# A change to a kernel

A Trainium2 kernel in raw Bass. Each change is traced through the code before it is run; then its result is given, and at the end why.

## The inputs

From the reference program:

~~~python
D_MODEL = 1024
BATCH = 1
SEQ = 128
DEPTH = 2
DEC_BATCH = 1
DEC_SEQ = 512
PAST_LEN = 128
GRID_W = 64
N_HEADS = 16
N_KV_HEADS = 4
HEAD_DIM = 64
GROUP = N_HEADS // N_KV_HEADS
Q_W = N_HEADS * HEAD_DIM
KV_W = N_KV_HEADS * HEAD_DIM
CONV_W = D_MODEL // 2
CONV_K = 3
IN_W = Q_W + 2 * KV_W + 3 * CONV_W + 2 * D_MODEL
N_EXPERTS = 16
EC_FACTOR = 2
D_EXPERT = 1024
Q_BLOCK = 128
AXIS_DIM = HEAD_DIM // 2
ROPE_THETA = 10000.0
EPS = 1e-6
kernel_name = "hybrid_conv_gqa_ec_diffusion_step"
_drawn_inputs = setup_inputs
def setup_inputs(seed: int = 0) -> dict:
    key = jax.random.key(seed)
    ks = jax.random.split(key, 24)
    f32 = jnp.float32
    nrm = lambda k, s, sc: (jax.random.normal(k, s, f32) * sc)
    return {
        'x_prompt': nrm(ks[0], (BATCH, SEQ, D_MODEL), 1.0),
        'x_sample': nrm(ks[1], (DEC_BATCH, DEC_SEQ, D_MODEL), 1.0),
        'cache_k': nrm(ks[2], (DEC_BATCH, DEPTH, PAST_LEN, N_KV_HEADS, HEAD_DIM), 1.0),
        'cache_v': nrm(ks[3], (DEC_BATCH, DEPTH, PAST_LEN, N_KV_HEADS, HEAD_DIM), 1.0),
        'c': nrm(ks[4], (DEC_BATCH, D_MODEL), 1.0),
        'c_ctx': nrm(ks[5], (D_MODEL,), 1.0),
        'w_mod': nrm(ks[6], (DEPTH, D_MODEL, 6 * D_MODEL), 0.5 * D_MODEL ** -0.5),
        'b_mod': nrm(ks[7], (DEPTH, 6 * D_MODEL), 0.02),
        'norm1': 1.0 + nrm(ks[8], (DEPTH, D_MODEL), 0.02),
        'norm2': 1.0 + nrm(ks[9], (DEPTH, D_MODEL), 0.02),
        'w_in': nrm(ks[10], (DEPTH, D_MODEL, IN_W), D_MODEL ** -0.5),
        'q_norm': 1.0 + nrm(ks[11], (DEPTH, HEAD_DIM), 0.02),
        'k_norm': 1.0 + nrm(ks[12], (DEPTH, HEAD_DIM), 0.02),
        'conv_w': nrm(ks[13], (DEPTH, CONV_K, CONV_W), CONV_K ** -0.5),
        'w_conv_out': nrm(ks[14], (DEPTH, CONV_W, D_MODEL), CONV_W ** -0.5),
        'w_attn_out': nrm(ks[15], (DEPTH, Q_W, D_MODEL), Q_W ** -0.5),
        'w_o': nrm(ks[16], (DEPTH, D_MODEL, D_MODEL), D_MODEL ** -0.5),
        'w_router': nrm(ks[17], (DEPTH, D_MODEL, N_EXPERTS), D_MODEL ** -0.5),
        'w_gate': nrm(ks[18], (DEPTH, N_EXPERTS, D_MODEL, D_EXPERT), D_MODEL ** -0.5),
        'w_up': nrm(ks[19], (DEPTH, N_EXPERTS, D_MODEL, D_EXPERT), D_MODEL ** -0.5),
        'w_down': nrm(ks[20], (DEPTH, N_EXPERTS, D_EXPERT, D_MODEL), D_EXPERT ** -0.5),
        'final_norm': 1.0 + nrm(ks[21], (D_MODEL,), 0.02),
    }
def setup_inputs(seed=0):
    import zlib
    import numpy as np
    out = dict(_drawn_inputs(seed))
    spreads = {}
    factors = {'cache_k': 8.0,
     'cache_v': 7.39,
     'norm1': 2.803,
     'norm2': 6.439,
     'q_norm': 8.0,
     'k_norm': 3.068,
     'final_norm': 2.751}
    for name, (base, spread) in spreads.items():
        noise = np.random.default_rng([zlib.crc32(name.encode()), seed]).standard_normal(out[name].shape)
        drawn = base * np.exp(spread * noise) if base else spread * noise
        out[name] = __import__('jax').numpy.asarray(drawn.astype(out[name].dtype))
    for name, factor in factors.items():
        out[name] = (out[name] * factor).astype(out[name].dtype)
    return out
~~~

## The kernel

This version passes the check below. Parts that the changes do not touch are left out, as marked.

~~~python
from contextlib import ExitStack, contextmanager
import numpy as np
import concourse.bass as bass
from concourse import mybir
F32 = mybir.dt.float32
F32R = mybir.dt.float32r
ALU = mybir.AluOpType
ACT = mybir.ActivationFunctionType
AX = mybir.AxisListType
ds = bass.ds
P = 128
D = 1024
KT = D // P
DEPTH = 2
LAT, CTX = 512, 128
T = LAT + CTX
NT = T // P
LT = LAT // P
H, KV, HD = 16, 4, 64
GRID_W = 64
QW, KVW, CW = H * HD, KV * HD, D // 2
E = 16
DE = 1024
CAP_L = 2 * LAT // E
CAP_C = 2 * CTX // E
SL = CAP_L + CAP_C
# ... lines 27 to 31 left out
UW = 256
# ... lines 33 to 38 left out
U_Q, U_K, U_V, U_CONV, U_GATE, U_GT, U_AO, U_WO = 0, 4, 5, 6, 12, 20, 24, 28
UNITS = 32
# ... lines 41 to 50 left out
SIDES = 22
PIECES = [(w, b, kh) for b in range(2) for w in range(2) for kh in range(2)] + [(2, b, kh) for kh in range(2) for b in range(2)]
ITEMS = NT * H
class Signal:
    def __init__(self, sem, per_layer, before=0):
        self.sem, self.per_layer, self.before = sem, per_layer, before
    def at(self, layer, n):
        return layer * self.per_layer + (self.before + n)
# ... lines 59 to 80 left out
def build(nc, x_prompt, x_sample, cache_k, cache_v, c, c_ctx, w_mod, b_mod, norm1, norm2, w_in, q_norm,
# ... lines 82 to 84 left out
    with ctx:
        KB = 1024
        B0 = 16640
        def at(name, shape, dt, off):
            return nc.alloc_sbuf_tensor_at(name, shape, dt, offset=B0 + off)
# ... lines 90 to 101 left out
        ident = small("ident", [P, P])
# ... lines 103 to 115 left out
        A2 = small("A2", [P, KT, 2])
# ... lines 117 to 133 left out
        vals = small("vals", [SL, 2])
        minus_half = small("minus_half", [P, 1])
        ring = [at(f"ring{s}", [P, KH, 512], F32, (44 + 8 * s) * KB) for s in range(RING)]
        ring_lo = [at(f"ring_lo{s}", [P, KH, 512], F32R, (44 + 8 * s) * KB) for s in range(RING)]
# ... lines 138 to 143 stand in the diff
        hTlo = at("hTlo", [P, KT, T], F32R, 187 * KB)
        oThi = at("oThi", [P, KT, T], F32R, 167 * KB)
# ... lines 146 to 171 left out
        ot = at("ot", [P, D], F32, 54 * KB)
        qs = [at(f"qs{s}", [P, 4, P], F32R, (163 + 2 * s) * KB) for s in range(2)]
# ... lines 174 to 180 stand in the diff
        hidhi = at("hidhi", [P, KT, SL], F32R, 25 * KB)
        xhi = at("xhi", [P, KT, 2, SL], F32R, 124 * KB)
        xg_lat = at("xg_lat", [P, D], F32, 161 * KB)
        xg_ctx = at("xg_ctx", [2 * CAP_C, D], F32, 136 * KB)
        hid = [at(f"hid{s}", [SL, 512], F32, (129 + 2 * s) * KB) for s in range(2)]
        hidlo = at("hidlo", [P, KT, SL], F32R, 133 * KB)
        yhi = at("yhi", [SL, 2, D], F32R, 136 * KB)
        ym = at("ym", [SL, 2, D], F32, 144 * KB)
        ylo = at("ylo", [SL, 2, D], F32R, 144 * KB)
        S = at("S", [P, NT, 2, SL], F32R, 152 * KB)
# ... lines 191 to 200 left out
        tp = [bank(0, 2), bank(2, 2)]
# ... lines 202 to 226 left out
        def sig(name, per_layer, before=0):
            return Signal(sem(name), per_layer, before)
# ... lines 229 to 235 stand in the diff
        pool_split_lo = sig("pool_split_lo", len(POOL_LO) * E // 2)
# ... lines 237 to 251 left out
        unit_done = sig("unit_done", UNITS, 2)
# ... lines 253 to 256 left out
        zhi_ready = sig("zhi_ready", 2)
# ... lines 258 to 264 stand in the diff
        qt_ready = sig("qt_ready", ITEMS // 4, 1)
        qs_ready = sig("qs_ready", ITEMS // 4, 1)
        s_ready = sig("s_ready", ITEMS, 4)
        nmax_ready = sig("nmax_ready", ITEMS)
        p_ready = sig("p_ready", ITEMS, 2)
        pt_ready = sig("pt_ready", ITEMS, 2)
        pts_ready = sig("pts_ready", ITEMS, 1)
        pv_done = sig("pv_done", ITEMS, 2)
# ... lines 273 to 282 left out
        affT_ready = sig("affT_ready", 1)
# ... lines 284 to 290 stand in the diff
        side_taken = [sig(f"side_taken{s}", SIDES // 2 * E // 2, 1) for s in range(2)]
# ... lines 292 to 297 left out
        yhi_ready = sig("yhi_ready", 2 * E)
        ylo_ready = sig("ylo_ready", 2 * E)
        def f32(ap):
            return ap.bitcast(F32)
        block = ctx.enter_context(nc.Block())
        @block.sync
        def _(sp):
# ... lines 305 to 315 left out
            def mod_piece(n):
                layer, j, kh = n // 24, n % 24 // 2, n % 2
                src = w_mod[layer].rearrange("(k p) n -> p k n", p=P)
# ... lines 319 to 327 left out
            with sp.Fori(0, DEPTH) as layer:
# ... lines 329 to 335 left out
                def unit(u, b, src):
                    sp.wait_ge(wlo_ready.sem, wlo_ready.at(layer, u - 1))
                    nk = src.shape[1]
                    sp.dma_start(raw[b][:, 0:nk, :], src).then_inc(raw_loaded[b].sem, 16)
                win = w_in[one].rearrange("o (k p) n -> p (o k) n", p=P)
                wco = w_conv_out[one].rearrange("o (k p) n -> p (o k) n", p=P)
                wao = w_attn_out[one].rearrange("o (k p) n -> p (o k) n", p=P)
# ... lines 343 to 358 left out
                sp.dma_start(nk_dst, k[:, LT, :]).then_inc(kv_stored.sem, 16)
                sp.dma_start(nv_dst, v[:, LT, :]).then_inc(kv_stored.sem, 16)
                with sp.Fori(0, 2) as i:
                    for b in range(2):
                        unit(U_GT + 2 * i + b, b, win[:, :, ds(OGT + (2 * i + b) * UW, UW)])
                sp.wait_ge(wlo_ready.sem, wlo_ready.at(layer, U_AO))
                for b in range(2):
# ... lines 366 to 376 stand in the diff
                sp.wait_ge(kv_stored.sem, kv_stored.at(layer, 32))
                sp.sem_inc(waits_passed, 1)
                sp.wait_ge(x_ready.sem, x_ready.at(layer, 1))
                sp.sem_inc(waits_passed, 1)
                with sp.Fori(0, E) as e:
                    for n, (w, b, kh) in enumerate(PIECES):
                        sp.wait_ge(ring_done.sem, ring_done.at(layer, EP * e + (n + 1 - RING)))
                        src = (w_gate, w_up, w_down)[w][one][:, ds(e, 1)].rearrange("l e (k p) n -> p (l e k) n", p=P)
# ... lines 385 to 428 left out
        def _(act):
# ... lines 430 to 438 left out
            with act.Fori(0, MOD_GROUPS) as i:
                for n in range(EP):
                    act.wait_ge(ring_loaded[n % RING].sem, i * 32 + 16 * (n // RING + 1))
                    act.wait_ge(ring_done.sem, i * EP + (n + 1))
                    act.activation(ring_hi[n % HI][:, :, :], ring[n % RING][:, :, :], ACT.Copy).then_inc(ring_split_hi.sem, 1)
                    for j in {5: (0,), 7: (1,), 9: (2,), 11: (3, 4, 5)}.get(n, ()):
                        act.wait_ge(ring_done.sem, i * EP + (HI + 2 * j + 2))
                        act.wait_ge(mod_cols_done, i * 6 + (j + 1))
                        act.activation(mod_rows[j % 2][:, :], ps[0:4, 512 * (j % 2):512 * (j % 2 + 1)], ACT.Copy)                           .then_inc(mod_rows_ready, 1)
            def squares(layer, t, row):
                if t >= 2:
# ... lines 450 to 457 stand in the diff
                    act.wait_ge(unit_done.sem, unit_done.at(layer, 2 * h + (b + 1)))
# ... lines 459 to 463 left out
                act.activation(gbc[:, :, :].rearrange("p s d -> p (s d)"), bank(4, 4), ACT.Copy).then_inc(rows_taken.sem, 1)
                act.wait_ge(rows_ready.sem, rows_ready.at(layer, 2))
                act.activation(g2mix[0:64, :], ps[0:64, 2048:3072], ACT.Copy)
                act.activation(g2mix[64:SL, :], ps[64:SL, 3072:4096], ACT.Copy).then_inc(rows_taken.sem, 1)
                for t in range(NT):
                    act.wait_ge(h32_ready.sem, h32_ready.at(layer, t + 1))
                    act.activation(hThi[:, :, t * P:(t + 1) * P], hb1[t % 2][:, :, :], ACT.Copy).then_inc(hi_ready.sem, 1)
                split(0, 0)
                with act.Fori(0, 2) as i:
# ... lines 473 to 475 left out
                    take(i, 1, q[:, :, ds(i * (2 * UW) + UW, UW)])
                split(2, 1)
                take(2, 0, k[:, :, :].rearrange("p t n -> p (t n)"))
                split(3, 0)
# ... lines 480 to 493 stand in the diff
                    split(U_GATE // 2 + i, 1, KT // 2)
                    act.wait_ge(acc_taken[1].sem, acc_taken[1].at(layer, U_GATE // 2 + i))
                    take(U_GATE // 2 + i, 0, tw[:, :], ACT.Sigmoid)
                    split(U_GATE // 2 + 1 + i, 0)
                for j in range(4):
                    if j < 3:
                        if j:
                            split((U_GT + j + 1) // 2, (j + 1) % 2)
                        else:
                            split(U_GT // 2, 1)
                    take((U_GT + j) // 2, j % 2, G[:, 2 * j:2 * j + 2, :].rearrange("p a n -> p (a n)"), ACT.Sigmoid)
# ... lines 505 to 517 stand in the diff
                    act.activation(qsp[:, :, 0, :].bitcast(F32R), q[:, ds(t, 1), :].rearrange("p o (h d) -> p (o h) d", h=H), ACT.Copy).then_inc(qhi_ready.sem, 1)
                    def queries(g):
                        act.wait_ge(qt_ready.sem, qt_ready.at(layer, t * 4 + (g + 1)))
                        act.wait_ge(s_ready.sem, s_ready.at(layer, base + (4 * g - 4)))
                        act.activation(qs[g % 2][:, :, :].rearrange("p h n -> p (h n)"), qtp, ACT.Copy).then_inc(qs_ready.sem, 1)
                    queries(0)
                    act.wait_ge(o_ready.sem, o_ready.at(layer, t * 2))
                    for j in range(H):
# ... lines 526 to 528 left out
                        act.wait_ge(pt_ready.sem, pt_ready.at(layer, base + (j - 1)))
# ... lines 530 to 532 left out
                    act.activation(oThi[:, :, ds(t * P, P)], bank(0, 2).rearrange("p (k n) -> p k n", k=KT), ACT.Copy).then_inc(ohi_ready.sem, 1)
                with act.Fori(0, LT) as t:
# ... lines 535 to 543 stand in the diff
                    split(u // 2, u % 2)
                act.wait_ge(x_ready.sem, x_ready.at(layer, 1))
                for t in range(NT):
                    squares(layer, t, 1)
                for t in range(NT):
                    act.wait_ge(xn_ready.sem, xn_ready.at(layer, NT + t + 1))
                    act.activation(xnhi[:, t, :], xnb2[t % 2][:, :], ACT.Copy).then_inc(hi_ready.sem, 1)
# ... lines 551 to 553 left out
                with act.Fori(0, E // 2) as p:
                    for m in range(PP + 4):
                        for e, r in ((0, m), (1, m - EP)):
                            if r in (9, 12):
                                b = int(r == 12)
                                act.wait_ge(hidT_ready.sem, hidT_ready.at(layer, p * 4 + (2 * e + b + 1)))
                                act.activation(hidhi[:, 4 * b:4 * b + 4, :].rearrange("p a n -> p (a n)"), hidT_ps[b],
                                               ACT.Copy).then_inc(hidhi_ready.sem, 1)
                        if m < PP:
                            act.wait_ge(ring_loaded[m % RING].sem, ring_loaded[m % RING].at(layer, p * 64 + 16 * (m // RING + 1)))
                            act.wait_ge(ring_done.sem, ring_done.at(layer, p * PP + (m + 1 - HI)))
                            act.activation(ring_hi[m % HI][:, :, :], ring[m % RING][:, :, :], ACT.Copy).then_inc(ring_split_hi.sem, 1)
                        if m == 3:
                            for n in range(4):
# ... lines 568 to 583 stand in the diff
                                act.wait_ge(ring_done.sem, ring_done.at(layer, p * PP + (EP * e + 4 * b + 2)))
                                act.activation(hid[b][:, :], gate_ps[b], ACT.Silu).then_inc(silu_ready.sem, 1)
                            if r in (14, 15):
                                b = r - 14
                                act.wait_ge(ym_ready.sem, ym_ready.at(layer, p * 4 + (2 * e + b + 1)))
                                cols = slice(512 * b, 512 * (b + 1))
                                act.activation(yhi[:, e, cols], ym[:, e, cols], ACT.Copy).then_inc(yhi_ready.sem, 1)
            act.wait_ge(x_ready.sem, x_ready.at(DEPTH, 0))
            for t in range(NT):
# ... lines 593 to 599 stand in the diff
            pe.wait_ge(params_loaded, 160)
            pe.transpose(ps[:, 0:P], rowsA[:, :], ident[:, :])
            pe.transpose(ps[:, P:P + 40], rowsB[:, :], ident[0:40, 0:40]).then_inc(setup_tp, 1)
# ... lines 603 to 624 left out
            with pe.Fori(0, DEPTH) as layer:
# ... lines 626 to 680 left out
                for kt in range(6):
                    pe.wait_ge(ksplit.sem, ksplit.at(layer, kt + 1))
                    if kt >= 2:
                        pe.wait_ge(kst_ready.sem, kst_ready.at(layer, kt - 1))
# ... lines 685 to 691 stand in the diff
                def attend(t, nk, key0):
                    base = t * H
                    n = nk * P
                    pe.wait_ge(qsplit.sem, qsplit.at(layer, t + 1))
# ... lines 696 to 703 left out
                    for j in range(1, H + 4):
# ... lines 705 to 724 left out
                        if 4 <= j:
# ... lines 726 to 729 left out
                            for a in range(nk):
                                g = i // 4
                                kt = key0 // P + a
# ... lines 733 to 776 left out
                with pe.Fori(0, E // 2) as p:
                    def side_use(n):
                        pe.wait_ge(side_taken[n % 2].sem, side_taken[n % 2].at(layer, p * (SIDES // 2) + n // 2))
                        return side[n % 2]
                    pe.wait_ge(S_ready.sem, S_ready.at(layer, p + 1))
                    for n in range(4):
                        out = side_use(n)[0:(P, 2 * CAP_C)[n // 2], :]
                        cols = slice(512 * (n % 2), 512 * (n % 2 + 1))
                        tiles = (range(LT), (LT,))[n // 2]
                        for t in tiles:
                            for part in (xnhi, xnlo):
                                chosen = Sg_lat[:, t] if n < 2 else Sg_ctx[:, :, :]
# ... lines 789 to 811 stand in the diff
                            ins = pe.matmul(out[0:SL, e:e + 1], f32(S[:, t, e, :]), aff[:, t, ds(p * 2 + e, 1)],
                                            start=(t == 0), stop=(t == NT - 1))
                    ins.then_inc(side_ready.sem, 1)
                    pe.wait_ge(xlo_ready.sem, xlo_ready.at(layer, p * 2 + 2))
                    for m in range(PP):
# ... lines 817 to 834 left out
                        if r in (5, 8):
                            b = int(r == 8)
                            pe.wait_ge(hid_ready.sem, hid_ready.at(layer, p * 4 + (2 * e + b + 1)))
                            for j in range(4):
# ... lines 839 to 845 stand in the diff
                            out = side_use(12 + NT * b + t)
                            for n, (e, part) in enumerate(((0, yhi), (0, ylo), (1, yhi), (1, ylo))):
                                ins = pe.matmul(out[:, :], ST[:, e, t * P:(t + 1) * P], part[:, e, 512 * b:512 * (b + 1)],
                                                start=(n == 0), stop=(n == 3))
                            ins.then_inc(side_ready.sem, 1)
        @block.vector
        def _(dve):
# ... lines 853 to 875 left out
            with ch.layers() as layer:
# ... lines 877 to 884 left out
                B1, B2 = modl[:, 0:8, :], modl[:, 24:32, :]
# ... lines 886 to 891 left out
                def modulate(n, t, hb, A, B):
# ... lines 893 to 896 left out
                    wide = [P, KT, P]
# ... lines 898 to 905 left out
                for t in range(NT):
                    modulate(0, t, hb1, A1, B1)
                    dve.wait_ge(hi_ready.sem, hi_ready.at(layer, t + 1))
                    sl = slice(t * P, (t + 1) * P)
                    dve.tensor_tensor(hTlo[:, :, sl], hb1[t % 2][:, :, :], f32(hThi[:, :, sl]), ALU.subtract)\
# ... lines 911 to 917 stand in the diff
                def result(h, b):
                    dve.wait_ge(unit_done.sem, unit_done.at(layer, 2 * h + (b + 1)))
# ... lines 920 to 923 left out
                def head_squares(src, nh, dst):
                    dve.tensor_tensor(t1[:, 0:nh * HD], src, src, ALU.mult).then_inc(dve_chain, 1)
# ... lines 926 to 928 left out
                def head_norm(src, t, nh, r, g, tc, tn, last=False):
                    v3 = src.rearrange("p (h d) -> p h d", h=nh)
                    wide = [P, nh, HD]
# ... lines 932 to 951 left out
                def prepare(step):
                    if step == 0:
                        dve.wait_ge(acc_taken[0].sem, acc_taken[0].at(layer, 3))
                        dve.wait_ge(acc_taken[1].sem, acc_taken[1].at(layer, 3))
                        for t in range(NT):
                            head_squares(q[:, t, :], H, rq[:, t, :])
                    if step == 1:
                        for t in range(NT):
                            head_squares(k[:, t, :], KV, rk[:, t, :])
                        dve.sem_inc(ssq_ready.sem, 1)
                        dve.wait_ge(lp_loaded.sem, lp_loaded.at(layer, 48))
                        dve.tensor_scalar(gq[:, :], gq[:, :], HD ** -0.5, None, ALU.mult).then_inc(dve_chain, 1)
                        dve.wait_ge(dve_chain, ch.next())
                        for g, tc, tn in ((gq, qC, qS), (gk, kC, kS)):
                            dve.tensor_tensor(tc[:, :, :], cosT[:, :, :], g[:, :].unsqueeze(1).to_broadcast([P, LT, HD]), ALU.mult)
                            gv = g[:, :].rearrange("p (a s d) -> p a s d", a=2, s=2)
                            for t in range(LT):
                                sv = sinT[:, t, :].rearrange("p (a s d) -> p a s d", a=2, s=2)
                                tv = tn[:, t, :].rearrange("p (a s d) -> p a s d", a=2, s=2)
                                for s in range(2):
                                    ins = dve.tensor_tensor(tv[:, :, s, :], sv[:, :, s, :], gv[:, :, 1 - s, :], ALU.mult)
                            ins.then_inc(dve_chain, 1)
                            dve.wait_ge(dve_chain, ch.next())
                    if step == 2:
                        dve.wait_ge(rqk_ready.sem, rqk_ready.at(layer, 1))
                        for t in range(2):
                            head_norm(q[:, t, :], t, H, rq[:, t, :], gq, qC, qS)
                    if step == 3:
                        for t in range(2, 4):
                            head_norm(q[:, t, :], t, H, rq[:, t, :], gq, qC, qS)
                    if step == 4:
                        head_norm(q[:, LT, :], LT, H, rq[:, LT, :], gq, qC, qS)
                    if step == 5:
                        for t in range(NT):
                            head_norm(k[:, t, :], t, KV, rk[:, t, :], gk, kC, kS)
# ... lines 987 to 1002 stand in the diff
                    r = result((u + 1) // 2, (u + 1) % 2).rearrange("p (a n) -> p a n", a=2)
                    dve.tensor_tensor(ub[:, :, 1:LAT + 1], r[:, :, 0:LAT], gcs[:, :, 0:LAT], ALU.mult)
                    ins = dve.tensor_tensor(ub[:, :, LAT + 2:T + 2], r[:, :, LAT:T], gcs[:, :, LAT:T], ALU.mult)
                    ins.then_inc(acc_taken[(u + 1) % 2].sem, 1)
                    dve.wait_ge(acc_taken[(u + 1) % 2].sem, acc_taken[(u + 1) % 2].at(layer, (u + 1) // 2 + 1))
                    for tap, off in ((1, 1), (0, 0), (2, 2)):
                        for a in range(2):
                            w = colsB[:, ds(layer * 12 + (16 + 4 * tap + 2 * hf + a), 1)]
                            src, dst = ub[:, a, off:off + T + 1], cb[:, a, 1:T + 2]
                            if tap == 1:
                                ins = dve.tensor_scalar(dst, src, w, None, ALU.mult)
                            else:
# ... lines 1015 to 1025 stand in the diff
                    ins.then_inc(acc_taken[u % 2].sem, 1)
# ... lines 1027 to 1048 stand in the diff
                    dve.wait_ge(qhi_ready.sem, qhi_ready.at(layer, t + 1))
                    dve.tensor_tensor(qsp[:, :, 1, :], q[:, ds(t, 1), :].rearrange("p o (h d) -> p (o h) d", h=H),
                                      qsp[:, :, 0, :], ALU.subtract).then_inc(qsplit.sem, 1)
                    def normalise(half):
# ... lines 1053 to 1056 left out
                        dve.wait_ge(pv_done.sem, pv_done.at(layer, base + (8 * half + 8)))
# ... lines 1058 to 1062 left out
                    for j in range(H + 2):
# ... lines 1064 to 1070 left out
                        if j >= 2:
                            i = j - 2
                            dve.wait_ge(pt_ready.sem, pt_ready.at(layer, base + (i + 1)))
                            dve.wait_ge(pv_done.sem, pv_done.at(layer, base + (i - 1)))
# ... lines 1075 to 1078 left out
                    dve.tensor_tensor(oTlo[:, :, ds(t * P, P)], bank(0, 2).rearrange("p (k n) -> p k n", k=KT),
                                      f32(oThi[:, :, ds(t * P, P)]), ALU.subtract).then_inc(oT_ready.sem, 1)
# ... lines 1081 to 1090 stand in the diff
                    ins = dve.tensor_tensor(tw[:, :], result(h, b), g2, ALU.mult)
                    ins.then_inc(acc_taken[b].sem, 1)
# ... lines 1093 to 1101 left out
                for j in range(4):
                    h, b = (U_WO + j) // 2, j % 2
                    cols = slice(j * UW, (j + 1) * UW)
# ... lines 1105 to 1129 left out
                wide = [P, NT, E]
# ... lines 1131 to 1178 left out
                with ch.loop(E // 2, PAIR_STEPS) as p:
                    def side_result(n):
# ... lines 1181 to 1205 stand in the diff
                            if r in (9, 12):
                                b = int(r == 12)
                                dve.wait_ge(hidhi_ready.sem, hidhi_ready.at(layer, p * 4 + (2 * e + b + 1)))
                                hh = slice(4 * b, 4 * b + 4)
# ... lines 1210 to 1234 stand in the diff
                                kk = slice(4 * b, 4 * b + 4)
# ... lines 1236 to 1241 stand in the diff
                        src = side_result(12 + n)
                        xv = x[:, t, 512 * b:512 * (b + 1)]
                        dve.tensor_tensor(xv, xv, src, ALU.add).then_inc(side_taken[n % 2].sem, 1)
                dve.wait_ge(side_taken[1].sem, side_taken[1].at(layer, SIDES // 2 * E // 2))
                dve.sem_inc(x_ready.sem, 1)
# ... lines 1247 to 1282 left out
~~~

## The check

Each version is built for the chip and then run in the instruction-level simulator with its race detector on. The run must end, and the outputs must be finite and agree with the reference within bounds. A version can fail by a data race, a semaphore race, a deadlock, NaN or inf, wrong values, a read of memory that it has not written, or a refusal by the build. The simulator fills memory that was never written with NaN and refuses most reads of bytes that still belong to an earlier tile.

## Change 1, to the kernel above

~~~diff
--- before.py
+++ after.py
@@ -138,6 +138,7 @@
         ring_hi = [at(f"ring_hi{s}", [P, KH, 512], F32R, (92 + 8 * s) * KB) for s in range(HI)]
         mod_rows = [at(f"mod_rows{s}", [4, 512], F32, (124 + 2 * s) * KB) for s in range(2)]
         raw = [at(f"raw{s}", [P, KT, UW], F32, (44 + 8 * s) * KB) for s in range(2)]
+        raw_ao = [at(f"raw_ao{s}", [P, KT, UW], F32, (132 + 8 * s) * KB) for s in range(2)]
         whi = [at(f"whi{s}", [P, KT, UW], F32R, (60 + 8 * s) * KB) for s in range(2)]
         wlo = [at(f"wlo{s}", [P, KT, UW], F32R, (76 + 8 * s) * KB) for s in range(2)]
         hThi = at("hThi", [P, KT, T], F32R, 167 * KB)
@@ -174,7 +175,7 @@
         ck = at("ck", [P, KVW], F32, 59 * KB)
         kst = at("kst", [P, 2, KV, KEYS], F32R, 60 * KB)
         qsp = at("qsp", [P, H, 2, HD], F32, 84 * KB)
-        ksp = at("ksp", [P, 2, KV, 2, HD], F32, 49 * KB)
+        ksp = [at(f"ksp{s}", [P, 2, KV, 2, HD], F32, (44 + 4 * s) * KB) for s in range(2)]
         cv = at("cv", [P, KVW], F32, 162 * KB)
         xsel = at("xsel", [P, KT, 2, SL], F32, 20 * KB)
         xlo = at("xlo", [P, KT, 2, SL], F32R, 20 * KB)
@@ -229,7 +230,8 @@
         lp_loaded = sig("lp_loaded", 16 * 3)
         cache_loaded = sig("cache_loaded", 16 * 2)
         kv_stored = sig("kv_stored", 16 * 2)
-        raw_loaded = [sig(f"raw_loaded{s}", 16 * UNITS // 2) for s in range(2)]
+        raw_loaded = [sig(f"raw_loaded{s}", 16 * (UNITS // 2 - 1)) for s in range(2)]
+        raw_ao_loaded = [sig(f"raw_ao_loaded{s}", 16) for s in range(2)]
         ring_loaded = [sig(f"ring_loaded{s}", 16 * EU // RING, 16 * 2 * MOD_BLOCKS // RING) for s in range(RING)]
         ring_split_hi = sig("ring_split_hi", EU, 2 * MOD_BLOCKS)
         ring_split_lo = sig("ring_split_lo", len(DVE_LO) * E // 2, 2 * MOD_BLOCKS)
@@ -258,7 +260,7 @@
         z_ready = sig("z_ready", 2)
         khi_ready = sig("khi_ready", 6)
         ksplit = sig("ksplit", 6)
-        ktp_ready = sig("ktp_ready", 6, 1)
+        ktp_ready = sig("ktp_ready", 6, 2)
         kst_ready = sig("kst_ready", 6)
         qhi_ready = sig("qhi_ready", NT)
         qsplit = sig("qsplit", NT)
@@ -284,7 +286,7 @@
         slots_ready = sig("slots_ready", 1)
         slotsT_ready = sig("slotsT_ready", 1)
         S_ready = sig("S_ready", E // 2 + 1)
-        xsel_ready = sig("xsel_ready", E)
+        xsel_ready = sig("xsel_ready", E // 2)
         xhi_ready = sig("xhi_ready", E)
         xlo_ready = sig("xlo_ready", E)
         side_ready = sig("side_ready", SIDES * E // 2)
@@ -366,11 +368,13 @@
                     sp.wait_ge(acc_taken[b].sem, acc_taken[b].at(layer, U_AO // 2))
                 sp.dma_start(ck[:, :], cache_k[0][one].rearrange("l s h d -> (l s) (h d)")).then_inc(cache_loaded.sem, 16)
                 sp.dma_start(cv[:, :], cache_v[0][one].rearrange("l s h d -> (l s) (h d)")).then_inc(cache_loaded.sem, 16)
+                sp.wait_ge(qsplit.sem, qsplit.at(layer, NT))
+                for b in range(2):
+                    sp.dma_start(raw_ao[b][:, :, :], wao[:, :, b * UW:(b + 1) * UW]).then_inc(raw_ao_loaded[b].sem, 16)
                 sp.wait_ge(oT_ready.sem, oT_ready.at(layer, NT))
                 sp.sem_inc(waits_passed, 1)
-                with sp.Fori(0, 2) as i:
-                    for b in range(2):
-                        unit(U_AO + 2 * i + b, b, wao[:, :, ds((2 * i + b) * UW, UW)])
+                for b in range(2):
+                    sp.dma_start(raw[b][:, :, :], wao[:, :, (2 + b) * UW:(3 + b) * UW]).then_inc(raw_loaded[b].sem, 16)
                 with sp.Fori(0, 2) as i:
                     for b in range(2):
                         unit(U_WO + 2 * i + b, b, woo[:, :, ds((2 * i + b) * UW, UW)])
@@ -450,8 +454,12 @@
                     act.wait_ge(sq_ready.sem, sq_ready.at(layer, NT * row + t - 1))
                 act.activation(tp[t % 2], x[:, t, :], ACT.Square, accum_out=ss[:, row, t:t + 1]).then_inc(sq_ready.sem, 1)
             with act.Fori(0, DEPTH) as layer:
-                def split(h, b, nk=KT):
-                    act.wait_ge(raw_loaded[b].sem, raw_loaded[b].at(layer, (h + 1) * 16))
+                def split(h, b, nk=KT, raw=raw):
+                    if raw is raw_ao:
+                        act.wait_ge(raw_ao_loaded[b].sem, raw_ao_loaded[b].at(layer, 16))
+                    else:
+                        own = 0 if isinstance(h, int) and h > U_AO // 2 else 1
+                        act.wait_ge(raw_loaded[b].sem, raw_loaded[b].at(layer, (h + own) * 16))
                     act.wait_ge(unit_done.sem, unit_done.at(layer, 2 * h + (b - 1)))
                     act.activation(whi[b][:, 0:nk, :], raw[b][:, 0:nk, :], ACT.Copy).then_inc(whi_ready.sem, 1)
                 def take(h, b, out, func=ACT.Copy):
@@ -480,14 +488,17 @@
                 take(2, 1, v[:, :, :].rearrange("p t n -> p (t n)"))
                 for hf in range(2):
                     u = U_CONV + 3 * hf
-                    split((u + 1) // 2, (u + 1) % 2)
-                    if hf:
+                    if hf == 0:
+                        split((u + 1) // 2, (u + 1) % 2)
+                    else:
                         act.wait_ge(z_ready.sem, z_ready.at(layer, 1))
                     take(u // 2, u % 2, gcs[:, :, :].rearrange("p a n -> p (a n)"))
                     split((u + 2) // 2, (u + 2) % 2)
                     split((u + 3) // 2, (u + 3) % 2)
                     act.wait_ge(acc_taken[u % 2].sem, acc_taken[u % 2].at(layer, (u + 2) // 2 + 1))
                     act.activation(zhi[:, 2 * hf:2 * hf + 2, :], gcs[:, :, :], ACT.Copy).then_inc(zhi_ready.sem, 1)
+                    if hf == 0:
+                        split((u + 4) // 2, (u + 4) % 2)
                 act.wait_ge(qk_ready.sem, qk_ready.at(layer, 1))
                 act.sem_inc(waits_passed, 1)
                 with act.Fori(0, 4) as i:
@@ -505,13 +516,16 @@
                 act.wait_ge(unit_done.sem, unit_done.at(layer, U_AO))
                 act.wait_ge(wlo_ready.sem, wlo_ready.at(layer, U_AO))
                 act.wait_ge(cache_loaded.sem, cache_loaded.at(layer, 32))
-                for kt in range(6):
-                    src = ck[:, :] if kt == 0 else k[:, kt - 1, :]
-                    act.wait_ge(ktp_ready.sem, ktp_ready.at(layer, kt))
-                    act.activation(ksp[:, 0].bitcast(F32R), src.rearrange("p (v d) -> p v d", v=KV).unsqueeze(2).to_broadcast(
-                        [P, KV, 2, HD]), ACT.Copy).then_inc(khi_ready.sem, 1)
-                    act.wait_ge(ktp_ready.sem, ktp_ready.at(layer, kt + 1))
-                    act.activation(kst[:, :, :, kt * P:(kt + 1) * P], tp[kt % 2].rearrange("p (s v n) -> p s v n", s=2, v=KV), ACT.Copy).then_inc(kst_ready.sem, 1)
+                for kt in range(7):
+                    if kt < 6:
+                        src = ck[:, :] if kt == 0 else k[:, kt - 1, :]
+                        act.wait_ge(ktp_ready.sem, ktp_ready.at(layer, kt - 1))
+                        act.activation(ksp[kt % 2][:, 0].bitcast(F32R), src.rearrange("p (v d) -> p v d", v=KV).unsqueeze(2).to_broadcast(
+                            [P, KV, 2, HD]), ACT.Copy).then_inc(khi_ready.sem, 1)
+                    if kt:
+                        act.wait_ge(ktp_ready.sem, ktp_ready.at(layer, kt))
+                        act.activation(kst[:, :, :, (kt - 1) * P:kt * P], tp[(kt - 1) % 2].rearrange("p (s v n) -> p s v n", s=2, v=KV),
+                                       ACT.Copy).then_inc(kst_ready.sem, 1)
                 def attend(t, nk):
                     base = t * H
                     act.wait_ge(qt_ready.sem, qt_ready.at(layer, t * 4))
@@ -535,9 +549,9 @@
                     attend(t, 5)
                 attend(LT, 1)
                 act.wait_ge(oT_ready.sem, oT_ready.at(layer, NT))
-                split(U_AO // 2, 0)
+                split(U_AO // 2, 0, KT, raw_ao)
                 for j in range(4):
-                    split((U_AO + j + 1) // 2, (j + 1) % 2)
+                    split((U_AO + j + 1) // 2, (j + 1) % 2, KT, raw_ao if j == 0 else raw)
                     act.wait_ge(mrg_ready.sem, mrg_ready.at(layer, j + 1))
                     act.activation(mhi[:, 2 * j:2 * j + 2, :].rearrange("p a n -> p (a n)"), tw[:, :], ACT.Copy).then_inc(mhi_ready.sem, 1)
                 for u in range(U_WO + 1, UNITS):
@@ -568,16 +582,16 @@
                                 out = (xg_lat[:, :], xg_ctx[:, :])[n // 2][:, 512 * (n % 2):512 * (n % 2 + 1)]
                                 act.wait_ge(side_ready.sem, side_ready.at(layer, p * SIDES + (n + 1)))
                                 act.activation(out, side[n % 2][0:(P, 2 * CAP_C)[n // 2], :], ACT.Copy).then_inc(side_taken[n % 2].sem, 1)
-                            for b in range(2):
-                                act.wait_ge(xsel_ready.sem, xsel_ready.at(layer, p * 2 + (b + 1)))
-                                act.activation(xhi[:, 4 * b:4 * b + 4], xsel[:, 4 * b:4 * b + 4], ACT.Copy).then_inc(xhi_ready.sem, 1)
                             for e in range(2):
                                 for b in range(2):
-                                    n = 7 + 2 * e + b
+                                    n = 4 + 2 * e + b
                                     act.wait_ge(side_ready.sem, side_ready.at(layer, p * SIDES + (n + 1)))
                                     out = ST[:, e, 0:LAT] if b == 0 else ST[:, e, LAT:T]
                                     act.activation(out, side[n % 2][0:SL, 0:LAT if b == 0 else CTX], ACT.Copy)\
                                        .then_inc(side_taken[n % 2].sem, 1)
+                            for b in range(2):
+                                act.wait_ge(xsel_ready.sem, xsel_ready.at(layer, p + 1))
+                                act.activation(xhi[:, 4 * b:4 * b + 4], xsel[:, 4 * b:4 * b + 4], ACT.Copy).then_inc(xhi_ready.sem, 1)
                         for e, r in ((0, m), (1, m - EP)):
                             if r in (5, 9):
                                 b = int(r == 9)
@@ -593,7 +607,7 @@
                 squares(DEPTH, t, 0)
         @block.tensor
         def _(pe):
-            for signal, n in ((unit_done, 2), (ktp_ready, 1), (qt_ready, 1), (s_ready, 4), (pt_ready, 2), (pv_done, 2),
+            for signal, n in ((unit_done, 2), (ktp_ready, 2), (qt_ready, 1), (s_ready, 4), (pt_ready, 2), (pv_done, 2),
                               (otp_ready, 1), (ring_done, HI)):
                 pe.sem_inc(signal.sem, n)
             pe.sem_inc(mod_cols_done, 2)
@@ -685,7 +699,7 @@
                     for s in range(2):
                         for g in range(KV):
                             o = (s * KV + g) * P
-                            ins = pe.transpose(tp[kt % 2][:, o:o + P], ksp[:, s, g].rearrange("p a d -> p (a d)"), ident[:, :])
+                            ins = pe.transpose(tp[kt % 2][:, o:o + P], ksp[kt % 2][:, s, g].rearrange("p a d -> p (a d)"), ident[:, :])
                     ins.then_inc(ktp_ready.sem, 1)
                 pe.wait_ge(kst_ready.sem, kst_ready.at(layer, 6))
                 pe.sem_inc(waits_passed, 1)
@@ -789,23 +803,23 @@
                                 ins = pe.matmul(out, chosen.rearrange("p e c -> p (e c)"), part[:, t, cols], start=(t == tiles[0] and part is xnhi),
                                                 stop=(t == tiles[-1] and part is xnlo))
                         ins.then_inc(side_ready.sem, 1)
+                    for e in range(2):
+                        for b in range(2):
+                            out = side_use(4 + 2 * e + b)
+                            for n, t in enumerate(range(LT) if b == 0 else (LT,)):
+                                ins = pe.transpose(out[0:SL, n * P:(n + 1) * P], f32(S[:, t, e, :]), ident[:, :])
+                            ins.then_inc(side_ready.sem, 1)
                     for b in range(2):
-                        out = side_use(4 + b)
+                        out = side_use(8 + b)
                         for j in range(4):
                             ins = pe.transpose(out[:, j * P:(j + 1) * P], xg_lat[:, (4 * b + j) * P:(4 * b + j + 1) * P], ident[:, :])
                         ins.then_inc(side_ready.sem, 1)
-                    out = side_use(6)
+                    out = side_use(10)
                     pe.sem_inc(waits_passed, 1)
                     for j in range(KT):
                         ins = pe.transpose(out[:, j * 2 * CAP_C:(j + 1) * 2 * CAP_C], xg_ctx[:, j * P:(j + 1) * P],
                                            ident[0:2 * CAP_C, 0:2 * CAP_C])
                     ins.then_inc(side_ready.sem, 1)
-                    for e in range(2):
-                        for b in range(2):
-                            out = side_use(7 + 2 * e + b)
-                            for n, t in enumerate(range(LT) if b == 0 else (LT,)):
-                                ins = pe.transpose(out[0:SL, n * P:(n + 1) * P], f32(S[:, t, e, :]), ident[:, :])
-                            ins.then_inc(side_ready.sem, 1)
                     out = side_use(11)
                     for e in range(2):
                         for t in range(NT):
@@ -839,7 +853,7 @@
                                 ins = pe.transpose(hidT_ps[b][:, j * SL:(j + 1) * SL], hid[b][:, j * P:(j + 1) * P],
                                                    ident[0:SL, 0:SL])
                             ins.then_inc(hidT_ready.sem, 1)
-                    pe.wait_ge(side_taken[0].sem, side_taken[0].at(layer, p * (SIDES // 2) + 5))
+                    pe.wait_ge(side_taken[1].sem, side_taken[1].at(layer, p * (SIDES // 2) + 4))
                     for b in range(2):
                         pe.wait_ge(ylo_ready.sem, ylo_ready.at(layer, p * 4 + (3 + b)))
                         for t in range(NT):
@@ -911,7 +925,7 @@
                        .then_inc(lo_ready.sem, 1)
                     if t + 2 < NT:
                         scale(0, t + 2, xnb1)
-                def split(h, b, nk=KT):
+                def split(h, b, nk=KT, raw=raw):
                     dve.wait_ge(whi_ready.sem, whi_ready.at(layer, 2 * h + (b + 1)))
                     dve.tensor_tensor(wlo[b][:, 0:nk, :], raw[b][:, 0:nk, :], f32(whi[b][:, 0:nk, :]), ALU.subtract)\
                        .then_inc(wlo_ready.sem, 1)
@@ -987,16 +1001,12 @@
                         dve.sem_inc(qk_ready.sem, 1)
                 for hf in range(2):
                     u = U_CONV + 3 * hf
-                    split(u // 2, u % 2)
                     if hf == 0:
-                        prepare(0)
-                    else:
-                        prepare(3)
-                    split((u + 1) // 2, (u + 1) % 2)
-                    if hf == 0:
-                        prepare(1)
-                    else:
-                        prepare(4)
+                        split(u // 2, u % 2)
+                        split((u + 1) // 2, (u + 1) % 2)
+                    prepare(3 * hf)
+                    split((u + 2) // 2, (u + 2) % 2)
+                    prepare(3 * hf + 1)
                     for col in (0, LAT + 1, T + 2):
                         dve.memset(ub[:, :, col:col + 1], 0.0)
                     dve.wait_ge(acc_taken[u % 2].sem, acc_taken[u % 2].at(layer, u // 2 + 1))
@@ -1015,11 +1025,8 @@
                                 ins = dve.scalar_tensor_tensor(out=dst, in0=src, scalar=w, in1=dst, op0=ALU.mult, op1=ALU.add)
                         ins.then_inc(dve_chain, 1)
                         dve.wait_ge(dve_chain, ch.next())
-                    split((u + 2) // 2, (u + 2) % 2)
-                    if hf == 0:
-                        prepare(2)
-                    else:
-                        prepare(5)
+                    split((u + 3) // 2, (u + 3) % 2)
+                    prepare(3 * hf + 2)
                     r = result((u + 2) // 2, u % 2).rearrange("p (a n) -> p a n", a=2)
                     dve.tensor_tensor(gcs[:, :, 0:LAT], r[:, :, 0:LAT], cb[:, :, 1:LAT + 1], ALU.mult)
                     ins = dve.tensor_tensor(gcs[:, :, LAT:T], r[:, :, LAT:T], cb[:, :, LAT + 2:T + 2], ALU.mult)
@@ -1027,22 +1034,23 @@
                     dve.wait_ge(zhi_ready.sem, zhi_ready.at(layer, hf + 1))
                     dve.tensor_tensor(zlo[:, 2 * hf:2 * hf + 2, :], gcs[:, :, :], f32(zhi[:, 2 * hf:2 * hf + 2, :]), ALU.subtract)\
                        .then_inc(z_ready.sem, 1)
+                    if hf == 0:
+                        split((u + 4) // 2, (u + 4) % 2)
                 with dve.Fori(0, 4) as i:
-                    split(U_GATE // 2 + i, 0)
                     split(U_GATE // 2 + i, 1, KT // 2)
+                    split(U_GATE // 2 + 1 + i, 0)
                     dve.wait_ge(acc_taken[0].sem, acc_taken[0].at(layer, U_GATE // 2 + 1 + i))
                     dve.tensor_tensor(mixed[:, ds(i * 2, 2), :].rearrange("p a n -> p (a n)"), result(U_GATE // 2 + i, 1), tw[:, :],
                                       ALU.mult).then_inc(acc_taken[1].sem, 1)
-                with dve.Fori(0, 2) as i:
-                    for b in range(2):
-                        split(U_GT // 2 + i, b)
+                for u in range(U_GT + 1, U_AO):
+                    split(u // 2, u % 2)
                 dve.wait_ge(cache_loaded.sem, cache_loaded.at(layer, 32))
                 dve.sem_inc(waits_passed, 1)
                 for kt in range(6):
                     dve.wait_ge(khi_ready.sem, khi_ready.at(layer, kt + 1))
                     src = (ck[:, :] if kt == 0 else k[:, kt - 1, :]).rearrange("p (v d) -> p v d", v=KV)
                     for a in range(2):
-                        ins = dve.tensor_tensor(ksp[:, 1, :, a, :], src, ksp[:, 0, :, a, :], ALU.subtract)
+                        ins = dve.tensor_tensor(ksp[kt % 2][:, 1, :, a, :], src, ksp[kt % 2][:, 0, :, a, :], ALU.subtract)
                     ins.then_inc(ksplit.sem, 1)
                 def attend(t, nk):
                     base = t * H
@@ -1081,10 +1089,10 @@
                 with ch.loop(LT, 2) as t:
                     attend(t, 5)
                 attend(LT, 1)
-                split(U_AO // 2, 0)
+                split(U_AO // 2, 0, KT, raw_ao)
                 for j in range(4):
                     h, b = (U_AO + j) // 2, j % 2
-                    split((U_AO + j + 1) // 2, (j + 1) % 2)
+                    split((U_AO + j + 1) // 2, (j + 1) % 2, KT, raw_ao if j == 0 else raw)
                     if j:
                         dve.wait_ge(m_ready.sem, m_ready.at(layer, j))
                     g2 = G[:, 2 * j:2 * j + 2, :].rearrange("p a n -> p (a n)")
@@ -1181,25 +1189,22 @@
                         dve.wait_ge(side_ready.sem, side_ready.at(layer, p * SIDES + (n + 1)))
                         return side[n % 2]
                     def tokens(b):
-                        src = side_result(4 + b).rearrange("p (k e c) -> p k e c", k=4, e=2)
+                        src = side_result(8 + b).rearrange("p (k e c) -> p k e c", k=4, e=2)
                         for dd in range(4 * b, 4 * b + 4):
                             ins = dve.tensor_scalar(xsel[:, dd, :, 0:CAP_L], src[:, dd % 4], A2[:, dd, 0:1], B2[:, dd, 0:1],
                                                     ALU.mult, ALU.add)
                         ins.then_inc(side_taken[b].sem, 1)
                     def context_tokens():
-                        src = side_result(6)[:, 0:KT * 2 * CAP_C].rearrange("p (k e c) -> p k e c", k=KT, e=2)
-                        for dd in range(KT):
-                            ins = dve.tensor_scalar(xsel[:, dd, :, CAP_L:SL], src[:, dd], A2[:, dd, 1:2], B2[:, dd, 1:2],
-                                                    ALU.mult, ALU.add)
-                            if dd == 3:
-                                ins.then_inc(xsel_ready.sem, 1)
-                        ins.then_inc(side_taken[0].sem, 1)
-                        dve.wait_ge(side_taken[0].sem, side_taken[0].at(layer, p * (SIDES // 2) + 4))
-                        dve.sem_inc(xsel_ready.sem, 1)
+                        src = side_result(10)[:, 0:KT * 2 * CAP_C].rearrange("p (k e c) -> p k e c", k=KT, e=2)
+                        wide = [P, KT, 2, CAP_C]
+                        xc = xsel[:, :, :, CAP_L:SL]
+                        dve.tensor_tensor(xc, src, A2[:, :, 1:2].unsqueeze(3).to_broadcast(wide), ALU.mult).then_inc(side_taken[0].sem, 1)
+                        dve.wait_ge(side_taken[0].sem, side_taken[0].at(layer, p * (SIDES // 2) + 6))
+                        dve.tensor_tensor(xc, xc, B2[:, :, 1:2].unsqueeze(3).to_broadcast(wide), ALU.add).then_inc(xsel_ready.sem, 1)
                     for m in range(PP + 5):
                         for e, r in ((1, m - EP), (0, m)):
-                            if r in (7, 11):
-                                b = int(r == 11)
+                            if r in (6, 10):
+                                b = int(r == 10)
                                 dve.wait_ge(silu_ready.sem, silu_ready.at(layer, p * 4 + (2 * e + b + 1)))
                                 dve.wait_ge(ring_done.sem, ring_done.at(layer, p * PP + (EP * e + 4 * b + 4)))
                                 dve.tensor_tensor(hid[b][:, :], hid[b][:, :], up_ps[b], ALU.mult).then_inc(hid_ready.sem, 1)
@@ -1210,25 +1215,25 @@
                                 dve.tensor_tensor(hidlo[:, hh, :].rearrange("p a n -> p (a n)"), hidT_ps[b],
                                                   f32(hidhi[:, hh, :].rearrange("p a n -> p (a n)")), ALU.subtract)\
                                    .then_inc(hidlo_ready.sem, 1)
+                            if r in (15, 16):
+                                b = r - 15
+                                cols = slice(512 * b, 512 * (b + 1))
+                                dve.wait_ge(yhi_ready.sem, yhi_ready.at(layer, p * 4 + (2 * e + b + 1)))
+                                dve.tensor_tensor(ylo[:, e, cols], ym[:, e, cols], f32(yhi[:, e, cols]), ALU.subtract)\
+                                   .then_inc(ylo_ready.sem, 1)
                             if r in (14, 15):
                                 b = r - 14
                                 cols = slice(512 * b, 512 * (b + 1))
                                 dve.wait_ge(ring_done.sem, ring_done.at(layer, p * PP + (EP * e + 11 + b)))
                                 dve.scalar_tensor_tensor(out=ym[:, e, cols], in0=down_ps[b], scalar=vals[:, e:e + 1],
                                                          in1=g2mix[0:SL, cols], op0=ALU.mult, op1=ALU.mult).then_inc(ym_ready.sem, 1)
-                            if r in (15, 16):
-                                b = r - 15
-                                cols = slice(512 * b, 512 * (b + 1))
-                                dve.wait_ge(yhi_ready.sem, yhi_ready.at(layer, p * 4 + (2 * e + b + 1)))
-                                dve.tensor_tensor(ylo[:, e, cols], ym[:, e, cols], f32(yhi[:, e, cols]), ALU.subtract)\
-                                   .then_inc(ylo_ready.sem, 1)
                         if m in DVE_LO:
                             dve.wait_ge(ring_split_hi.sem, ring_split_hi.at(layer, p * PP + (m + 1)))
                             dve.tensor_tensor(ring_lo[m % RING][:, :, :], ring[m % RING][:, :, :], f32(ring_hi[m % HI][:, :, :]),
                                               ALU.subtract).then_inc(ring_split_lo.sem, 1)
-                        if m in (1, 2):
-                            tokens(m - 1)
-                        if m == 2:
+                        if m == 1:
+                            tokens(0)
+                            tokens(1)
                             context_tokens()
                             for b in range(2):
                                 dve.wait_ge(xhi_ready.sem, xhi_ready.at(layer, p * 2 + (b + 1)))
@@ -1236,6 +1241,7 @@
                                 dve.tensor_tensor(xlo[:, kk], xsel[:, kk], f32(xhi[:, kk]), ALU.subtract).then_inc(xlo_ready.sem, 1)
                         if m == 3:
                             dve.tensor_copy(vals[:, :], side_result(11)[0:SL, 0:2]).then_inc(side_taken[1].sem, 1)
+                        if m == 7:
                             selection(p + 1)
                     for n in range(2 * NT):
                         b, t = n // NT, n % NT
~~~

### Trace

1. Hunks in order.
- `raw_ao` added: two [128,8,256] F32 buffers, 132–140 and 140–148 KB.
- `ksp` becomes two 4 KB slots, 44–48 and 48–52 KB.
- `raw_loaded` drops to 15 loads per layer and slot; `raw_ao_loaded` is new.
- `ktp_ready` offset goes 1→2; `xsel_ready` becomes one per pair.
- Sync: units 24, 25 load into `raw_ao` after `qsplit`; units 26, 27 load into `raw` after `oT_ready`.
- ACT: `split` thresholds; unit 10's split moves; the K loop is software-pipelined; `raw_ao` is passed; ST copies precede `xhi`.
- PE: preset of 2; `ksp[kt % 2]`; side uses renumbered (ST 4–7, tokens 8–9, context 10); the ST wait changes.
- DVE: split order shifted one unit earlier; `ksp` slots; `raw_ao`; context tokens as two wide ops; `hid` product at r 6/10; `ylo` before `ym`; both `tokens` at m=1; `selection` at m=7.

2. `raw_loaded` counts. Slot 0 gets units 0,2,…,22 (12 loads), then 26, 28, 30: 15 in all, which is `UNITS // 2 - 1`. For h ≤ 11 the wait is (h+1)·16. For h = 13, `own` is 0 and the wait is 13·16; unit 26 is the 13th load. h = 15 waits 15·16, the last. Loop-variable h is not an `int`, so `own` is 1; its largest value is `U_GATE // 2 + 1 + 3` = 10, correct. Units 24 and 25 wait on their own 16 per layer. Each count names the right load.

3. Does the `raw_ao` load overwrite live bytes? The load follows `sp.wait_ge(qsplit.sem, qsplit.at(layer, NT))`. The `qsplit` increment sits on the DVE subtract that reads `q`, after `qhi_ready` from ACT's read, so `q` is dead at 5. The lines placing `q`, `k`, `v`, `G` and `mixed` are left out, so which bytes lie at 132–148 KB cannot be settled. The chosen wait fits a buffer laid over `q`. Among printed tensors, `xg_ctx`, `hidlo`, `yhi` and `ym` are in that range, all used only after `x_ready`. Both engines read `raw_ao` before the first merge result: DVE's two `raw_ao` splits precede j=0's product.

4. Units 26 and 27 go into 44–60 KB after `oT_ready.at(layer, NT)`. The previous readers of `raw` were units 22 and 23, whose DVE splits precede attention in DVE order; `ot` and `ksp` are consumed before the last `oT_ready`. Unit 28 then waits `wlo_ready` 27, meaning unit 26 was split. No unguarded overwrite is visible.

5. `ksp` slots. ACT waits `wlo_ready.at(layer, U_AO)`, so raw units 22/23 were read before 44–52 KB is written. kt=0: threshold 2−1=1, preset 2, passes. kt=1: threshold 2, passes, writes slot 1; then at(1)=3 waits for tile 0's transposes and copies tp[0]. kt=2: at(1) frees slot 0. kt=6: only the copy of tile 5 from tp[1]. Layer 1, kt=0 needs 7 and the count stands at 8. PE at kt=2 needs `kst_ready` 1, the copy ACT makes in trip 1. Thus tp[0] is empty before reuse, and ACT reads banks other than the ones PE writes. An attention buffer possibly at 44–49 KB is unseen, but PE waits `kst_ready` 6 before attending, so `ksp` is dead then.

6. Do the reordered DVE splits still cover every unit once, in order? hf=0: 6, 7, 8, 9, 10. hf=1: 11, 12. Gate trips: (13,14), (15,16), (17,18), (19,20). Then 21–23. Half splits (`KT // 2`) stay on odd units 13–19, matching ACT.

7. Can the order deadlock? DVE split 8 needs ACT split 8, which follows `take` of unit 6; of the splits, PE unit 6 needs only `wlo_ready` 7. DVE split 9 needs ACT split 9, requiring unit 7 done, supplied by split 7. Split 10 follows `z_ready`, and ACT's split 10 needs units 0–8 done; the result of 8 was already read. Split 11 needs ACT past `z_ready` 1 and `take` 9, whose wlo was made in hf=0. Split 14 in gate trip 0 needs ACT's `take` of unit 12 after `acc_taken[1]` 6, given by unit 11's product in hf=1. Trip 1's ACT wait at 7 needs DVE's product of 13, which waits for nothing later. `qk_ready` comes from `prepare(5)`, before split 13. No cycle.

8. Side slots. Slot 0 serves n=0,2,4,6 (ACT), 8 and 10 (DVE); slot 1 serves 1,3,5,7 (ACT), 9, 11 (DVE); 12–21 alternate. That is 11 each per pair. `side_use(8)` needs 4 takes of slot 0, covering `xg_lat` columns 0–511 from n=0. `side_use(9)` needs 4 of slot 1. n=10 reads `xg_ctx` from n=2 and 3, both covered. The final wait `side_taken[1]` at +4 counts 1,3,5,7, ST's last copy; ST's other copies precede it on ACT.

9. Deadlock at m=1? DVE waits in `tokens(0)` for side 9, which needs ACT's m=3 ST copies. ACT's m=0–3 ring copies need `ring_done` only up to the prior pair (HI slots), and not DVE of this pair. The four ST copies now precede the `xsel_ready` wait, which is what lets `tokens` proceed. Had they stayed behind it, a cycle would exist; here it is broken.

10. Context tokens. `src` is [128,8,2,16] in PSUM; A2 slice [128,8,1] becomes [128,8,1,1] and broadcasts to `wide`. There are three free dims, and the Trainium skill's page on DVE scalar operands gives this instruction three 3-D patterns. Only one input is PSUM. The add reads the product on the same engine, and the same skill's VectorE page warns that such a read needs a semaphore: the wait is at +6, and slot 0's takes 0,2,4,6,8,10 make exactly six, the sixth being the product. PE's next slot 0 use, n=12, cannot add early. Is a wrong increment able to meet it? The first five are chained by `side_use`, so no.

11. `xsel_ready.at(layer, p + 1)`: one per pair, 8 per layer. Its increment is on the add, after both `tokens` in DVE order. ACT then makes `xhi`; DVE waits `xhi_ready` per half before `xlo` overwrites the same bytes.

12. `hid` product at r=6: silu at ACT r=5 and pieces 0–3 done, which need lo splits ≤3. At r=10: ACT r=9, pieces ≤7. The lo splits among these that DVE makes are behind it. `ylo` b=0 before `ym` b=1 at r=15 needs `yhi` b=0 at ACT r=14, needing only `ym` b=0 from DVE r=14. For e=1 the last DVE step is m=28, inside PP+5=29.

13. `selection(p + 1)` at m=7 follows DVE's wait for side 11, PE's last read of the pair's S. Its lines are left out.

14. Forecast: no fault found. The riskiest access is the `raw_ao` load at 132–148 KB during attention, closed by the `qsplit.at(layer, NT)` wait so far as the printed lines show; residual doubt is the unseen layout and the semaphore total. A pass is expected.

Verdict before the run: it passes the check (chance of passing: 83 in 100).

### Result

The version passed the check.

## Why change 1 passed

A near version failed with a semaphore race:

~~~text
SemaphoreRace: SP (I-529) increments semaphore 117:raw_loaded0 from 208 to 224 and is not ordered after Activation (I-1540)'s wait for it >= 208, which can be met by SP (I-515) (incremented it to 208) and also by this update: on hardware the wait may pass after either.
~~~

From that version to this one:

~~~diff
--- before.py
+++ after.py
@@ -231,5 +231,6 @@
         cache_loaded = sig("cache_loaded", 16 * 2)
         kv_stored = sig("kv_stored", 16 * 2)
-        raw_loaded = [sig(f"raw_loaded{s}", 16 * UNITS // 2) for s in range(2)]
+        raw_loaded = [sig(f"raw_loaded{s}", 16 * (UNITS // 2 - 1)) for s in range(2)]
+        raw_ao_loaded = [sig(f"raw_ao_loaded{s}", 16) for s in range(2)]
         ring_loaded = [sig(f"ring_loaded{s}", 16 * EU // RING, 16 * 2 * MOD_BLOCKS // RING) for s in range(RING)]
         ring_split_hi = sig("ring_split_hi", EU, 2 * MOD_BLOCKS)
@@ -370,5 +371,5 @@
                 sp.wait_ge(qsplit.sem, qsplit.at(layer, NT))
                 for b in range(2):
-                    sp.dma_start(raw_ao[b][:, :, :], wao[:, :, b * UW:(b + 1) * UW]).then_inc(raw_loaded[b].sem, 16)
+                    sp.dma_start(raw_ao[b][:, :, :], wao[:, :, b * UW:(b + 1) * UW]).then_inc(raw_ao_loaded[b].sem, 16)
                 sp.wait_ge(oT_ready.sem, oT_ready.at(layer, NT))
                 sp.sem_inc(waits_passed, 1)
@@ -455,5 +456,9 @@
             with act.Fori(0, DEPTH) as layer:
                 def split(h, b, nk=KT, raw=raw):
-                    act.wait_ge(raw_loaded[b].sem, raw_loaded[b].at(layer, (h + 1) * 16))
+                    if raw is raw_ao:
+                        act.wait_ge(raw_ao_loaded[b].sem, raw_ao_loaded[b].at(layer, 16))
+                    else:
+                        own = 0 if isinstance(h, int) and h > U_AO // 2 else 1
+                        act.wait_ge(raw_loaded[b].sem, raw_loaded[b].at(layer, (h + own) * 16))
                     act.wait_ge(unit_done.sem, unit_done.at(layer, 2 * h + (b - 1)))
                     act.activation(whi[b][:, 0:nk, :], raw[b][:, 0:nk, :], ACT.Copy).then_inc(whi_ready.sem, 1)
~~~

The likeliest break is load counting: unit 24 is now fetched early into `raw_ao[0]`, and unit 26 is issued after `oT_ready` without a `wlo_ready` wait.

In the near version both raised `raw_loaded0`. The even units 0–22 give 12·16 = 192; unit 24 lifts it to 208 (likely I-515), unit 26 to 224 (likely I-529). ACT's `split(U_AO // 2, 0, KT, raw_ao)` waited for 208, and both sides start after `oT_ready`, so nothing ordered the second increment after that wait, or after the increment to 208 that it counted. The message names the first of these: the increment is not ordered after the wait, which can be met by either update. The Trainium skill's DMA page agrees: a later DMA's early engine completions can fill an earlier one's count, so each in-flight slot needs its own semaphore. Stale weights on a chip are possible; not run.

Here `.then_inc(raw_ao_loaded[b].sem, 16)` takes the early load off `raw_loaded`. Slot 0 counts 192, then unit 26 makes 208, which `(h + own) * 16` awaits at h = 13, `own` = 0. The next increment, unit 28, sits behind `wlo_ready.at(layer, u - 1)` = 27, so unit 26 is already split and ACT's 208 wait has passed. The loop `unit(U_AO + 2 * i + b, …)` of the kernel before the change gave every load that guard.

The trace in hindsight. Steps 2 and 4 decided it: 15 loads, 13·16 for unit 26, and "Unit 28 then waits `wlo_ready` 27". Step 2 matched totals without asking whether two loads could be in flight on one semaphore, and step 14 ranked the `raw_ao` bytes riskiest instead.

Step 9 has a false phrase: "waits in `tokens(0)` for side 9". `side_result(8 + b)` gives side 8; only the awaited count is `p * SIDES + 9`. Step 3's list omits `hid[1]` (131–133 KB) and `ylo`, both also later than `x_ready`.

Steps 3, 5, 9 and 13 leaned on left-out lines: layout, attention buffers, `HI`, `selection`. The pass settles the layout and semaphore-total doubts for the simulator and build only.

To carry over. When a prefetch moves a DMA ahead so that two loads counted by one semaphore can be in flight, check that the second increment is ordered after the wait for the first, or after the increments that this wait counts; matching totals do not show it.
